# A change to a kernel

A Trainium2 kernel in raw Bass. Each change is traced through the code before it is run; then its result is given, and at the end why.

## The inputs

From the reference program:

~~~python
D_MODEL = 1024
BATCH = 1
SEQ = 512
DEPTH = 2
BLOCK = 128
RET_HEADS = 4
RET_DIM = 128
SB_HEADS = 8
SB_DIM = 64
DIFF_HEADS = 8
DIFF_DIM = 64
REL_BUCKETS = 32
REL_MAX_DIST = 128
D_FF = 2816
CONV_W = 3
ALPHA = (2 * DEPTH) ** 0.25
BETA = (8 * DEPTH) ** -0.25
LN_EPS = 1e-5
ROPE_BASE = 10000.0
RET_W = RET_HEADS * RET_DIM
SB_W = SB_HEADS * SB_DIM
EVEN_IN = 4 * RET_W + 3 * SB_W
EVEN_SPLITS = [RET_W, 2 * RET_W, 3 * RET_W, 4 * RET_W, 4 * RET_W + SB_W, 4 * RET_W + 2 * SB_W]
DIFF_W = DIFF_HEADS * 2 * DIFF_DIM
ODD_IN = 3 * DIFF_W
N_EVEN = (DEPTH + 1) // 2
N_ODD = DEPTH // 2
DEPTH_2 = 1
MEM_LEN = 256
EPS = 1e-6
SSD_INNER = 2 * D_MODEL
SSD_HEAD_DIM = 64
SSD_HEADS = SSD_INNER // SSD_HEAD_DIM
SSD_GROUPS = 4
SSD_HPG = SSD_HEADS // SSD_GROUPS
SSD_STATE = 128
SSD_CONV = 5
SSD_CHUNK = 128
SSD_XBC = SSD_INNER + 2 * SSD_GROUPS * SSD_STATE
ATTN_HEAD_DIM = 64
ATTN_Q_HEADS = D_MODEL // ATTN_HEAD_DIM
ATTN_KV_HEADS = 4
ATTN_WINDOW = 128
ATTN_BLOCK = 128
def setup_inputs(seed=0):
    out = dict(first_inputs(seed))
    for name, value in second_inputs(seed + 1).items():
        if name != "x":
            out[name + "_2"] = value
    return out
def setup_inputs(seed=0):
    import zlib
    import numpy as np
    out = dict(_drawn_inputs(seed))
    spreads = {}
    factors = {'lam_q1': 8.0,
     'lam_q2': 2.918,
     'lam_k2': 4.496,
     'subln_g': 8.0,
     'conv_b': 4.76,
     'norm_mix_g_2': 3.53,
     'conv_b_2': 3.3,
     'ssd_norm_g_2': 5.574,
     'attn_sink_2': 64.0,
     'norm_xattn_g_2': 8.0,
     'norm_mem_g_2': 8.0,
     'norm_ffn_g_2': 4.266,
     'norm_final_g_2': 8.058,
     'd_skip_2': 8.0}
    for name, (base, spread) in spreads.items():
        noise = np.random.default_rng([zlib.crc32(name.encode()), seed]).standard_normal(out[name].shape)
        drawn = base * np.exp(spread * noise) if base else spread * noise
        out[name] = __import__('jax').numpy.asarray(drawn.astype(out[name].dtype))
    for name, factor in factors.items():
        out[name] = (out[name] * factor).astype(out[name].dtype)
    return out
~~~

## The kernel

This version passes the check below. Parts that the changes do not touch are left out, as marked.

~~~python
import math
from contextlib import ExitStack
import numpy as np
import concourse.bass as bass
from concourse import mybir
F32 = mybir.dt.float32
F32R = mybir.dt.float32r
ALU = mybir.AluOpType
ACT = mybir.ActivationFunctionType
AX_X = mybir.AxisListType.X
ds = bass.ds
P = 128
S = 512
CH = S // P
D = 1024
KD = D // P
FF = 2816
KF = FF // P
RET_H, SB_H, DIFF_H = 4, 8, 8
MEM = 256
# ... lines 21 to 25 left out
RING = 4
BLK = 8
# ... lines 28 to 38 left out
UB, TB = {}, {}
_u = _t = 0
for _name, _tiles, _blocks in STAGES:
    UB[_name], TB[_name] = _u, _t
# ... lines 43 to 57 left out
CONST = {}
# ... lines 59 to 63 left out
XH, XL = 0, 8
BIG = 16
RES = 60
TMP = 68
N_SLOTS = 76
HALF = 256
# ... lines 70 to 75 left out
        for start, count, tensor in self.regions:
# ... lines 77 to 80 left out
    def at(self, first, offset, lo=0, hi=S):
# ... lines 82 to 85 left out
class Units:
    def __init__(self, base, i=0, per=0):
        self.base, self.i, self.per = base, i, per
    def __add__(self, k):
        return Units(self.base + k, self.i, self.per)
    @property
    def slot(self):
        return self.base % RING
    @property
    def count(self):
        return self.i * self.per + self.base
    @property
    def in_slot(self):
        return self.i * (self.per // RING) + self.base // RING
class Spare:
    def __init__(self, bank, n):
        self.bank, self.in_bank = bank, n
class PsBank:
    def __init__(self, ps, b):
        self.ps, self.b = ps, b
# ... lines 106 to 108 left out
class Tiles:
    def __init__(self, base, i=0, per=0):
        self.base, self.i, self.per = base, i, per
    def __add__(self, k):
        return Tiles(self.base + k, self.i, self.per)
    @property
    def bank(self):
        return self.base % 2
    @property
    def in_bank(self):
        return self.i * (self.per // 2) + self.base // 2
def ffn_stage_numbers(stage):
    return {"up0": 0, "down0": 0, "up1": 1, "down1": 1, "ffn_in": 2, "ffn_out": 2}[stage]
def build(nc, dram, out):
    ctx = ExitStack()
    with ctx:
        base = (nc.sbuf_base + 63) // 64 * 64
        ctx.enter_context(nc.sbuf_tensor("arena_room", [P, N_SLOTS * S + 16], F32))
        def place(name, first, n, dtype):
            return first, n, nc.alloc_sbuf_tensor_at(name, [P, n, S], dtype, offset=base + first * S * 4)
        A = Slots(place("big", BIG, RES - BIG, F32), place("res_tmp", RES, N_SLOTS - RES, F32))
        AR = Slots(place("x_split", XH, BIG, F32R), place("big_r", BIG, RES - BIG, F32R))
        w_raw = ctx.enter_context(nc.sbuf_tensor("w_raw", [P, RING, BLK * P], F32))
        w_hi = ctx.enter_context(nc.sbuf_tensor("w_hi", [P, RING, BLK * P], F32R))
        w_lo = ctx.enter_context(nc.sbuf_tensor("w_lo", [P, RING, BLK * P], F32R))
        par = ctx.enter_context(nc.sbuf_tensor("par", [P, N_PAR], F32))
        const = ctx.enter_context(nc.sbuf_tensor("const", [P, N_CONST], F32))
        small = ctx.enter_context(nc.sbuf_tensor("small", [P, 128], F32))
        acc = [ctx.enter_context(nc.psum_tensor(f"acc{b}", [P, S], F32)) for b in range(2)]
        ps = ctx.enter_context(nc.psum_tensor("ps", [P, 6, S], F32))
        ident = const[:, CONST["ident"]:CONST["ident"] + P]
# ... lines 140 to 147 left out
        def sem(name):
            return ctx.enter_context(nc.semaphore(name))
        landed = [sem(f"w_landed{i}") for i in range(RING)]
        hi_done, lo_done, units_used = sem("w_hi_done"), sem("w_lo_done"), sem("w_units_used")
        acc += [PsBank(ps, b) for b in (2, 3)]
        acc_free = [sem(f"acc_free{b}") for b in range(4)]
        s = {}
        SHARED = {
# ... lines 156 to 185 left out
            "x_wt": ("d_wt", 96),
# ... lines 187 to 200 left out
        def ev(name):
            name = SHARED.get(name, (name, 0))[0]
            if name not in s:
                s[name] = sem(name)
            return s[name]
        def nth(name, n):
            return n + SHARED[name][1]
# ... lines 208 to 219 left out
        def load_unit(sp, u, wait=True):
            if wait:
                sp.wait_ge(lo_done, (u + (-RING)).count + 1)
            n = u.count
            src = dram["stream"][n] if isinstance(n, int) else dram["stream"][ds(n, 1)].rearrange("a p n -> p (a n)")
            sp.dma_start(w_raw[:, u.slot], src).then_inc(landed[u.slot], 16)
        def split_hi(act, u):
            if isinstance(u.count, int) and u.count >= N_UNITS:
                return
            act.wait_ge(landed[u.slot], 16 * (u.in_slot + 1))
            if u.base >= RING:
                act.wait_ge(units_used, (u + (-RING)).count + 1)
            act.activation(w_hi[:, u.slot], w_raw[:, u.slot], ACT.Copy).then_inc(hi_done, 1)
        def split_lo(dve, u):
            if isinstance(u.count, int) and u.count >= N_UNITS:
                return
            dve.wait_ge(hi_done, u.count + 1)
            dve.tensor_tensor(w_lo[:, u.slot], w_raw[:, u.slot], w_hi[:, u.slot].bitcast(F32),
                              ALU.subtract).then_inc(lo_done, 1)
        def product_tile(pe, u, t, hi, lo, blocks=(8,), n=S, ready=None):
            pe.wait_ge(acc_free[t.bank], t.in_bank + 1)
            a, k, total = acc[t.bank], 0, sum(blocks)
            parts = [slice(at, at + HALF) for at in range(0, n, HALF)]
            for m in blocks:
                pe.wait_ge(lo_done, u.count + 1)
                for b in range(m):
                    if ready is not None:
                        pe.wait_ge(ev(ready[0]), ready[1] + k + 1)
                    wh = w_hi[:, u.slot, b * P:(b + 1) * P]
                    wl = w_lo[:, u.slot, b * P:(b + 1) * P]
                    for w, x in ((wh, hi), (wh, lo), (wl, hi)):
                        for h in parts:
                            mm = pe.matmul(a[:, h], w, AR[:, x + k, h], start=(k == 0 and w is wh and x == hi and h.start == 0),
                                           stop=(k == total - 1 and w is wl), skip_group_check=True)
# ... lines 254 to 259 stand in the diff
            if isinstance(i, int) and 4 * i + j < 4:
                return Tiles(TB[stage] + j) if j < 2 else Spare(j, HEAD[stage])
            return Tiles(TB[stage] + j - 2, i, 4)
        def half_tile(pe, u, t, hi, lo, blocks, h, start=True, free=True, done=False, tail=False,
                      ready=None, between=()):
            if free:
                pe.wait_ge(acc_free[t.bank], t.in_bank + 1)
            a, k, total = acc[t.bank], 0, sum(blocks)
            cols = slice(HALF * h, HALF * h + HALF)
            for n, m in enumerate(blocks):
                pe.wait_ge(lo_done, u.count + 1)
                for b in range(m):
                    if ready is not None:
                        pe.wait_ge(ev(ready[0]), ready[1] + k + 1)
                    wh = w_hi[:, u.slot, b * P:(b + 1) * P]
                    wl = w_lo[:, u.slot, b * P:(b + 1) * P]
                    for w, x in ((wh, hi), (wh, lo), (wl, hi)):
                        mm = pe.matmul(a[:, cols], w, AR[:, x + k, cols], start=(start and k == 0 and w is wh and x == hi),
                                       stop=(k == total - 1 and w is wl), skip_group_check=True)
                    k += 1
                if done:
                    mm.then_inc(units_used, 1)
                elif tail and n == len(blocks) - 1:
                    mm.then_inc(ev("tail_a"), 1)
                if n < len(between):
                    between[n](pe)
                u = u + 1
        def tail_tile(stage, n, h):
            r = TAIL[stage]
            return Tiles(TB[stage] + n + r * h)
        def tail_pe(pe, stage, hi, lo, blocks, c):
            r, per = TAIL[stage], len(blocks)
            norm = [lambda e: ln_sum_pe(e, c, 0, stage), lambda e: ln_var_pe(e, c, 0)]
            for h in range(2):
                for n in range(KD - r, KD):
                    between = norm[n - (KD - r):][:1] if per == 1 else norm
                    half_tile(pe, Units(UB[stage] + per * n), tail_tile(stage, n, h), hi, lo, blocks, h,
                              done=(h == 1), tail=True, between=between if h == 1 else ())
        def head_pe(pe, stage, hi, lo, ready, c, before):
            norm = [lambda e: ln_sum_pe(e, c, 1, before), lambda e: ln_var_pe(e, c, 1)]
            for h in range(2):
                for j in range(4):
                    half_tile(pe, Units(UB[stage] + j), tile_of(stage, j), hi, lo, (8,), h, start=(h == 0), free=(h == 0),
                              done=(h == 1), ready=None if j else (ready[0], ready[1] + KD * h),
                              between=norm[j:j + 1] if h == 0 else ())
            with pe.Fori(1, dict((a, b) for a, b, _ in STAGES)[stage] // 4) as i:
                for j in range(4):
                    product_tile(pe, Units(UB[stage] + j, i, 4), tile_of(stage, j, i), hi, lo)
        def linear_pe(pe, stage, hi, lo, blocks=(8,), n=S, ready=None):
            tiles = dict((a, b) for a, b, _ in STAGES)[stage]
            def body(i, ready=None):
                for j in range(4):
                    product_tile(pe, Units(UB[stage] + j * len(blocks), i, 4 * len(blocks)),
                                 Tiles(TB[stage] + j, i, 4), hi, lo, blocks, n, None if j else ready)
            if ready is None:
                repeat(pe, tiles // 4, body)
            else:
                body(0, ready)
                with pe.Fori(1, tiles // 4) as i:
                    body(i)
        def tile_done(eng, u, units=1):
            eng.wait_ge(units_used, u.count + units)
        def evacuated(eng, t):
            eng.wait_ge(acc_free[t.bank], t.in_bank + 2)
# ... lines 324 to 349 left out
        def ln_rstd_act(act, c, h):
            n, v = LN_HALF[c] + h, ps[:, 1, half(h)]
            act.wait_ge(ev("ln_var"), n + 1)
            act.activation(v, v, ACT.Ln, bias=col("eps"), scale=1.0 / D).then_inc(ev("ln_log"), 1)
            act.wait_ge(ev("ln_log"), n + 1)
            act.activation(v, v, ACT.Exp, scale=-0.5).then_inc(ev("ln_rstd"), 1)
        def ln_hi_act(act, c, h, b, k):
            act.wait_ge(ev("ln_scaled"), KD * (LN_HALF[c] + h) + k + 1)
            act.activation(AR[:, XH + k, half(h)], A[:, RES + k, half(h)], ACT.Identity,
                           bias=col(b, k)).then_inc(ev("x_hi"), 1)
# ... lines 360 to 367 left out
        def ln_lo_dve(dve, c, h, b, k):
            dve.wait_ge(ev("x_hi"), KD * (LN_HALF[c] + h) + KD + k + 1)
            dve.scalar_tensor_tensor(AR[:, XL + k, half(h)], A[:, RES + k, half(h)], col(b, k),
                                     AR[:, XH + k, half(h)].bitcast(F32), ALU.add, ALU.subtract).then_inc(ev("x_lo"), 1)
# ... lines 372 to 391 left out
        def tail_dve(dve, stage, c, g, b):
# ... lines 393 to 401 left out
            def out_half(n, h):
# ... lines 403 to 407 left out
                dve.scalar_tensor_tensor(x, x, ALPHA, acc[t.bank][:, half(h)], ALU.mult, ALU.add).then_inc(acc_free[t.bank], 1)
# ... lines 409 to 463 left out
        def input_act(act):
            for k in range(KD):
                act.wait_ge(ev("x_t"), nth("x_t", k + 1))
                act.activation(AR[:, XH + k], ps[:, k % 6], ACT.Copy).then_inc(ev("x_hi"), 1)
# ... lines 468 to 482 left out
        def even_in_pe(pe):
            def body(i, ready=None):
                for j in range(4):
                    product_tile(pe, Units(UB["even_in"] + j, i, 4), Tiles(TB["even_in"] + j, i, 4), XH, XL,
                                 ready=None if j else ready)
# ... lines 488 to 491 left out
        def even_in_act(act):
# ... lines 493 to 505 left out
            def rest(first, n, func, scale=1.0):
                def body(i):
                    for j in range(4):
# ... lines 509 to 511 left out
                        act.activation(A.at(BIG, 4 * i + (first + j)), acc[t.bank][:], func,
                                       scale=scale).then_inc(acc_free[t.bank], 1)
# ... lines 514 to 519 left out
        def even_in_dve(dve):
            dve.wait_ge(ev("tables_in"), 16)
            for n in range(8):
# ... lines 523 to 526 left out
                dve.tensor_tensor(y, acc[t.bank][:], A[:, COS], ALU.mult).then_inc(acc_free[t.bank], 1)
# ... lines 528 to 592 left out
        def ret_act(act):
            table_of_exp_and_ln(act)
            act.wait_ge(ev("bias_out"), 16)
            for pair in PAIRS:
# ... lines 597 to 612 left out
                for h in pair:
                    act.wait_ge(ev("ret_log"), h + 1)
                    act.activation(q(h), q(h), ACT.Exp, scale=-0.5).then_inc(ev("ret_rstd"), 1)
                for h in pair:
                    act.wait_ge(ev("ret_y"), h + 1)
                    act.activation(AR[:, YH + h], o(h), ACT.Copy).then_inc(ev("y_hi"), 1)
        def ret_dve(dve):
            dve.wait_ge(ev("onehot_in"), 32)
            def weights(h):
                dve.wait_ge(ev("ret_s"), h + 1)
                if h >= 2:
                    dve.wait_ge(ev("ret_o"), h - 1)
                for c in range(CH):
                    dve.tensor_tensor(work(h)[:, OFF[c]:OFF[c] + LEN[c]],
                                      packed(h)[:, OFF[c]:OFF[c] + LEN[c]], A[:, DECAY + h, 0:LEN[c]],
                                      ALU.mult).then_inc(ev("ret_w"), 1)
# ... lines 629 to 653 left out
        def sb_pe(pe):
            def scores(h):
                if h >= 2:
                    pe.wait_ge(ev("sb_a"), h - 1)
                else:
                    pe.wait_ge(ev("ret_rstd"), RET_H)
                r = sb_half(h)
                for c in range(CH):
                    mm = pe.matmul(packed(h)[:, OFF[c]:OFF[c] + LEN[c]],
                                   A[r, SK + h // 2, c * P:(c + 1) * P], A[r, SQ + h // 2, c * P:S],
                                   start=(c < 3), stop=True, skip_group_check=True)
                mm.then_inc(ev("sb_z"), 1)
            def sums(h):
                pe.wait_ge(ev("sb_sp"), h + 1)
                for c in range(CH):
                    for e in range(c, CH):
                        n = LEN[e]
                        at = OFF[c] + LEN[c] - n
                        mm = pe.matmul(packed(h)[:, at:at + n], tri if e == c else negones,
                                       sb_work(h)[:, OFF[e]:OFF[e] + n], start=False, stop=True,
                                       skip_group_check=True)
                mm.then_inc(ev("sb_arg"), 1)
            def values(h):
                pe.wait_ge(ev("sb_a"), h + 1)
                if h % 2 == 0:
                    if h >= 4:
                        pe.wait_ge(ev("y_lo"), RET_H + h // 2 - 1)
                    else:
                        pe.wait_ge(ev("ret_o_sb"), RET_H)
                r = sb_half(h)
                for c in range(CH):
                    mm = pe.matmul(acc[h // 2 % 2][r, c * P:S],
                                   A[:, SV + h // 2, c * P + 64 * (h % 2):c * P + 64 * (h % 2) + 64],
                                   sb_work(h)[:, OFF[c]:OFF[c] + LEN[c]], start=(c == 0), stop=(c == 3),
                                   skip_group_check=True)
                mm.then_inc(ev("sb_o"), 1)
# ... lines 690 to 697 left out
        def sb_act(act):
            def softplus(h):
# ... lines 700 to 709 left out
                act.activation(w, w, ACT.Exp, scale=-1.0).then_inc(ev("sb_exp"), 1)
                act.wait_ge(ev("sb_exp"), h + 1)
                act.activation(w, w, ACT.Ln, bias=1.0).then_inc(ev("sb_log"), 1)
            def weights(h):
                act.wait_ge(ev("sb_neg"), h + 1)
                act.activation(sb_work(h)[:, 0:1280], packed(h)[:, 0:1280], ACT.Exp).then_inc(ev("sb_a"), 1)
            def result(t):
                act.wait_ge(ev("sb_o"), 2 * t + 2)
                act.activation(AR[:, YH + 4 + t], acc[t % 2][:], ACT.Copy).then_inc(ev("y_hi"), 1)
# ... lines 719 to 725 left out
        def sb_dve(dve):
# ... lines 727 to 742 left out
            def result(t):
                dve.wait_ge(ev("y_hi"), RET_H + t + 1)
                dve.tensor_tensor(AR[:, YL + 4 + t], acc[t % 2][:], AR[:, YH + 4 + t].bitcast(F32),
                                  ALU.subtract).then_inc(ev("y_lo"), 1)
# ... lines 747 to 768 left out
        def mixer_out_dve(dve, stage, c, g, b):
            for n in range(KD - TAIL[stage]):
# ... lines 771 to 774 left out
                dve.scalar_tensor_tensor(A[:, RES + n], A[:, RES + n], ALPHA, acc[t.bank][:],
                                         ALU.mult, ALU.add).then_inc(acc_free[t.bank], 1)
# ... lines 777 to 785 left out
        def conv_up_act(act, stage):
            f = ffn_stage_numbers(stage)
            def body(i):
                for q in range(2):
# ... lines 790 to 802 left out
                    act.activation(AR.at(GH, 2 * i + q), prod, ACT.Copy).then_inc(ev("g_hi"), 1)
# ... lines 804 to 806 left out
        def conv_up_dve(dve, stage):
            f = ffn_stage_numbers(stage)
            def body(i):
                for q in range(2):
                    up, gate, act_gate, prod = pair_work(q)
                    for m, x in ((0, up), (1, gate)):
# ... lines 813 to 821 left out
                        dve.scalar_tensor_tensor(x[:, 2:S], a[:, 0:S - 2], col(f"cw{f}", tile), x[:, 2:S],
                                                 ALU.mult, ALU.add).then_inc(acc_free[t.bank], 1)
# ... lines 824 to 835 left out
        def down_pe(pe, stage):
            f = ffn_stage_numbers(stage)
            for j in range(KD - TAIL.get(stage, 0)):
                product_tile(pe, Units(UB[stage] + 3 * j), Tiles(TB[stage] + j), GH, GL, DOWN,
                             ready=None if j else ("g_lo", KF * f))
# ... lines 841 to 972 left out
        def d_stat(it, k, n=1):
# ... lines 974 to 979 left out
        def diff_pe(pe):
            def scores(it):
                h, qt = divmod(it, CH)
                nk = P * (qt + 1)
                if it >= 2:
                    pe.wait_ge(ev("d_max"), 2 * (it - 1))
                else:
                    pe.wait_ge(ev("od_vtok"), nth("od_vtok", 8))
                for p in range(2):
                    r = slice(64 * p, 64 * p + 64)
                    mm = pe.matmul(d_scores(it, p)[:, 0:nk], A[r, DQ + h, qt * P:(qt + 1) * P],
                                   A[r, DK + h, 0:nk], start=True, stop=True)
                mm.then_inc(ev("d_s"), 1)
            def turn(it):
                pe.wait_ge(ev("d_w"), it + 1)
                if it >= 2:
                    pe.wait_ge(ev("d_wt"), it - 1)
                for c in range(it % CH + 1):
                    mm = pe.transpose(ps[:, 4 + it % 2, c * P:(c + 1) * P], d_soft(it, 0)[:, c * P:(c + 1) * P],
                                      ident)
                mm.then_inc(ev("d_t"), 1)
            def values(h, c):
                pe.wait_ge(ev("d_wt"), CH * (h + 1))
                if h >= 2 and c == 0:
                    pe.wait_ge(ev("d_rstd"), h - 1)
                mm = pe.matmul(acc[h % 2][:, c * P:S], A[:, DV + h, c * P:(c + 1) * P],
                               A[:, TMP + 4 * (h % 2) + c, c * P:S], start=(c == 0), stop=(c == 3))
                if c == 3:
                    mm.then_inc(ev("d_o"), 1)
# ... lines 1009 to 1023 left out
        def diff_act(act):
            def softmax(it):
                nk = P * (it % CH + 1)
                for p in range(2):
                    x = d_soft(it, p)[:, 0:nk]
                    act.wait_ge(ev("d_max"), 2 * it + p + 1)
                    act.activation(x, x, ACT.Exp, bias=d_stat(it, 2 + p), scale=-1.0,
                                   accum_out=d_stat(it, 4 + p)).then_inc(ev("d_exp"), 1)
            def turned(it):
                h, qt = divmod(it, CH)
                act.wait_ge(ev("d_t"), it + 1)
                if qt == 0 and h >= 2:
                    act.wait_ge(ev("d_o"), h - 1)
                act.activation(A[:, TMP + 4 * (h % 2):TMP + 4 * (h % 2) + qt + 1, qt * P:(qt + 1) * P],
                               ps[:, 4 + it % 2, 0:P * (qt + 1)].rearrange("p (c n) -> p c n", n=P),
                               ACT.Copy).then_inc(ev("d_wt"), 1)
# ... lines 1040 to 1065 left out
        def diff_dve(dve):
            def biased(it):
                h, qt = divmod(it, CH)
# ... lines 1069 to 1160 left out
        MC = MEM // P
# ... lines 1162 to 1224 left out
        def kv_pe(pe, n):
# ... lines 1226 to 1229 left out
            for k in range(KD):
                wh = w_hi[:, u.slot, k * P:(k + 1) * P]
                wl = w_lo[:, u.slot, k * P:(k + 1) * P]
# ... lines 1233 to 1356 left out
        def conv5_dve(dve, t, count, m, x):
            a = acc[t.bank]
            dve.wait_ge(ev("c5_now"), count + 1)
            for n, j in enumerate((0, 1, 3, 4)):
# ... lines 1361 to 1363 left out
                if n < 3:
                    ins.then_inc(ev("c5_tap"), 1)
                    dve.wait_ge(ev("c5_tap"), 3 * count + n + 1)
                else:
                    ins.then_inc(acc_free[t.bank], 1)
        def bcdt_act(act):
# ... lines 1370 to 1375 left out
            act.activation(d, a, ACT.Abs, bias=par[r, PAR["dtb"]:PAR["dtb"] + 1]).then_inc(ev("s_abs"), 1)
            act.wait_ge(ev("s_abs"), 1)
            act.activation(d, d, ACT.Exp, scale=-1.0).then_inc(ev("s_exp"), 1)
            act.wait_ge(ev("s_exp"), 1)
            act.activation(d, d, ACT.Ln, bias=1.0).then_inc(ev("s_log"), 1)
            act.activation(small[r, 40:41], par[r, PAR["alog"]:PAR["alog"] + 1], ACT.Exp).then_inc(ev("s_a"), 1)
# ... lines 1382 to 1409 left out
        def bcdt_dve(dve):
# ... lines 1411 to 1416 left out
            dve.tensor_scalar(e, a, par[r, PAR["dtb"]:PAR["dtb"] + 1], 0.0, ALU.add,
                              ALU.max).then_inc(acc_free[t.bank], 1)
# ... lines 1419 to 1427 left out
            def running_sums(c):
                dve.tensor_tensor_scan(rows[0:32, FORE[c]:FORE[c] + LEN[c]], A[0:32, ONE_ROWS, 0:LEN[c]],
                                       A[0:32, DA, c * P:S], 0.0, ALU.mult, ALU.add).then_inc(ev("s_rows"), 1)
# ... lines 1431 to 1480 left out
        def ssd_pe(pe):
            def heads(f, j, first=False):
# ... lines 1483 to 1489 left out
                for c in range(CH):
                    pe.wait_ge(ev("s_w"), 8 * f + (2 * c + 3))
                    for b in range(2):
                        pe.matmul(o(b, c * P, S), x(b, c), fore(f, b, c), start=(c == 0), stop=False,
                                  skip_group_check=True)
                    for b in range(2):
                        pe.matmul(o(b, 0, LENB[c]), x(b, c), back(f, b, c),
                                  start=False, stop=(c == 3), skip_group_check=True).then_inc(ev("s_pv"), 1)
# ... lines 1498 to 1533 left out
        def ssd_act(act):
# ... lines 1535 to 1540 left out
            def rstd(g):
                act.wait_ge(ev("s_vsum"), g + 1)
                act.activation(ps[:, 5], ps[:, 5], ACT.Ln, bias=col("eps", 1), scale=1.0 / S).then_inc(ev("s_vlog"), 1)
                act.wait_ge(ev("s_vlog"), g + 1)
                act.activation(ps[:, 5], ps[:, 5], ACT.Exp, scale=-0.5).then_inc(ev("s_vrstd"), 1)
            def highs(g):
                for k in range(4):
                    act.wait_ge(ev("s_bc"), 2 * CH)
                    act.wait_ge(ev("s_vn"), 4 * g + (k + 1))
                    act.activation(AR.at(VH, 4 * g + k), A.at(VL, 4 * g + k), ACT.Copy).then_inc(ev("s_vhi"), 1)
# ... lines 1551 to 1559 left out
            def group(g, first=False):
                for j in range(4):
# ... lines 1562 to 1576 left out
                    act.activation(A[:, VH + f], acc[(tx + 1).bank][:], ACT.Silu).then_inc(acc_free[(tx + 1).bank], 1)
# ... lines 1578 to 1692 left out
        def gated_act(act, stage, first, blocks):
# ... lines 1694 to 1696 left out
            def body(i):
                for j in range(4):
# ... lines 1699 to 1704 left out
                    act.activation(A[:, TMP + j % 2], acc[t.bank][:], ACT.Sigmoid).then_inc(acc_free[t.bank], 1)
# ... lines 1706 to 1710 left out
        def gated_dve(dve, stage, first, blocks):
            per = 1 + len(blocks)
            def body(i):
                for j in range(4):
# ... lines 1715 to 1722 left out
                    if first:
                        dve.tensor_tensor(g, g, acc[(t + 1).bank][:], ALU.mult).then_inc(acc_free[(t + 1).bank], 1)
                        evacuated(dve, t + 1)
                        dve.tensor_tensor(m, m, g, ALU.add).then_inc(ev("mixed"), 1)
                    else:
                        dve.tensor_tensor(m, g, acc[(t + 1).bank][:], ALU.mult).then_inc(acc_free[(t + 1).bank], 1)
# ... lines 1729 to 1736 left out
        def qkv_act(act):
# ... lines 1738 to 1751 left out
            for n in (10, 11):
                u, t = Units(UB["qkv"] + n), Tiles(TB["qkv"] + n)
                tile_done(act, u)
                act.activation(A[:, WQ + n], acc[t.bank][:], ACT.Copy).then_inc(acc_free[t.bank], 1)
                split_hi(act, u + RING)
        def qkv_dve(dve):
            dve.wait_ge(ev("tables_in"), 32)
            for n in range(10):
# ... lines 1760 to 1762 left out
                dve.tensor_tensor(y, acc[t.bank][:], A[:, COS2], ALU.mult).then_inc(acc_free[t.bank], 1)
# ... lines 1764 to 1783 left out
        def w_stat(it, k, n=1):
# ... lines 1785 to 1794 left out
        def win_pe(pe):
            stage_evacuated(pe, "qkv")
            transpose_pe(pe, (WV, WV + 1), CH, "wv_t", "wv_tok")
            def scores(it):
                f, qt = divmod(it, CH)
                first, n = win_keys(qt)
                if it >= 2:
                    pe.wait_ge(ev("w_max"), nth("w_max", 2 * (it - 1)))
                else:
                    pe.wait_ge(ev("wv_tok"), nth("wv_tok", 2))
                    pe.wait_ge(ev("q_rot"), 10)
                for b in range(2):
                    r = slice(64 * b, 64 * b + 64)
                    mm = pe.matmul(ps[:, 2 * (it % 2) + b, 0:n * P], A[r, WQ + f, qt * P:(qt + 1) * P],
                                   A[r, WK + f // 4, first * P:(first + n) * P], start=True, stop=True)
                mm.then_inc(ev("w_s"), 1)
            def turn(it):
                first, n = win_keys(it % CH)
                pe.wait_ge(ev("w_p"), 2 * (it + 1))
                if it >= 1:
                    pe.wait_ge(ev("w_wt"), nth("w_wt", 2 * it))
                for b in range(2):
                    for c in range(n):
                        mm = pe.transpose(ps[:, 4 + b, c * P:(c + 1) * P], w_soft(it, b)[:, c * P:(c + 1) * P], ident)
                mm.then_inc(ev("w_t"), 1)
            def values(f, c):
                pe.wait_ge(ev("w_wt"), nth("w_wt", 8 * (f + 1)))
                if f >= 2 and c == 0:
                    pe.wait_ge(ev("wo_lo"), nth("wo_lo", f - 1))
                for b in range(2):
                    lo, hi = P * max(0, c - 1), P * min(CH, c + 2)
                    v = A[:, WV + f // 4, c * P + 64 * b:c * P + 64 * b + 64]
                    mm = pe.matmul(acc[f % 2][64 * b:64 * b + 64, lo:hi], v, A[:, w_turned(f, b) + c, lo:hi],
                                   start=(c == 0), stop=(c == 3), skip_group_check=True)
                if c == 3:
                    mm.then_inc(ev("w_o"), 1)
# ... lines 1831 to 1839 left out
        def win_act(act):
            transpose_act(act, (WV, WV + 1), CH, "wv_t", "wv_tok")
            table_of_exp_and_ln(act)
            def softmax(it):
                n = P * win_keys(it % CH)[1]
                act.wait_ge(ev("w_neg"), 2 * it + 2)
                for b in range(2):
                    x = w_soft(it, b)[:, 0:n]
                    act.activation(x, x, ACT.Exp, bias=w_stat(it, 2 + b), scale=-1.0,
                                   accum_out=w_stat(it, 4 + b)).then_inc(ev("w_exp"), 1)
                act.wait_ge(ev("w_neg"), 2 * it + 3)
                act.activation(w_stat(it, 6, 2), w_stat(it, 0, 2), ACT.Exp).then_inc(ev("w_exp"), 1)
            def turned(it):
                f, qt = divmod(it, CH)
                first, n = win_keys(qt)
                act.wait_ge(ev("w_t"), nth("w_t", it + 1))
                if qt == 0 and f >= 2:
                    act.wait_ge(ev("w_o"), nth("w_o", f - 1))
                for b in range(2):
                    t = w_turned(f, b) + first
                    act.activation(A[:, t:t + n, qt * P:(qt + 1) * P],
                                   ps[:, 4 + b, 0:n * P].rearrange("p (c n) -> p c n", n=P),
                                   ACT.Copy).then_inc(ev("w_wt"), 1)
            def result(f):
                act.wait_ge(ev("w_o"), nth("w_o", f + 1))
                act.activation(AR[:, WOH + f], acc[f % 2][:], ACT.Copy).then_inc(ev("wo_hi"), 1)
# ... lines 1866 to 1873 left out
        def win_dve(dve):
            dve.tensor_scalar(NEG_SINK, par[:, PAR["sink"]:PAR["sink"] + 16], -1.0, None, ALU.mult).then_inc(ev("w_neg"), 1)
            dve.wait_ge(ev("w_neg"), 1)
            def masked(it):
                f, qt = divmod(it, CH)
# ... lines 1879 to 1903 left out
            def result(f):
                dve.wait_ge(ev("wo_hi"), nth("wo_hi", f + 1))
                dve.tensor_tensor(AR[:, WOL + f], acc[f % 2][:], AR[:, WOH + f].bitcast(F32),
                                  ALU.subtract).then_inc(ev("wo_lo"), 1)
            for it in range(W_ITEMS + 7):
# ... lines 1909 to 1912 left out
                if it >= 10 and it % CH == 2:
                    result(it // CH - 2)
# ... lines 1915 to 1918 left out
        def mix_pe(pe):
            linear_pe(pe, "mix_out", MH, ML, ready=("m_lo", nth("m_lo", 0)))
        def mix_act(act):
            for k in range(KD):
                act.wait_ge(ev("mixed"), k + 1)
                act.activation(AR[:, MH + k], A[:, MIX + k], ACT.Copy).then_inc(ev("m_hi"), 1)
            residual_act(act, "mix_out", 1, "xattn_g")
        def mix_dve(dve):
            for k in range(KD):
                dve.wait_ge(ev("m_hi"), nth("m_hi", k + 1))
                dve.tensor_tensor(AR[:, ML + k], A[:, MIX + k], AR[:, MH + k].bitcast(F32),
                                  ALU.subtract).then_inc(ev("m_lo"), 1)
            dve.wait_ge(ev("x_back"), 16)
            residual_dve(dve, "mix_out", 1, "xattn_g")
        RSTD = TMP + 6
        def residual_act(act, stage, c, g):
            for n in range(KD):
                split_hi(act, Units(UB[stage] + n + RING))
                evacuated(act, Tiles(TB[stage] + n))
                act.activation(AR[:, XH + n], A[:, RES + n], ACT.Identity, bias=0.0,
                               scale=col(g, n)).then_inc(ev("h_hi"), 1)
                square(act, c, RES, n)
        def residual_dve(dve, stage, c, g):
            for n in range(KD):
                u, t = Units(UB[stage] + n), Tiles(TB[stage] + n)
                x = A[:, RES + n]
                tile_done(dve, u)
                dve.tensor_tensor(x, x, acc[t.bank][:], ALU.add).then_inc(acc_free[t.bank], 1)
                split_lo(dve, u + RING)
                evacuated(dve, t)
                dve.wait_ge(ev("h_hi"), nth("h_hi", KD * c + n + 1))
                dve.scalar_tensor_tensor(AR[:, XL + n], x, col(g, n), AR[:, XH + n].bitcast(F32), ALU.mult,
                                         ALU.subtract).then_inc(ev("h_lo"), 1)
                add_square(dve, c, n)
        def factors_act(act, c):
            table_of_exp_and_ln(act)
            act.wait_ge(ev("rms_sum"), nth("rms_sum", c + 1))
            act.activation(ps[:, 2], ps[:, 2], ACT.Ln, bias=col("eps", 1), scale=1.0 / D).then_inc(ev("rms_log"), 1)
            act.wait_ge(ev("rms_log"), nth("rms_log", c + 1))
            act.activation(A[:, RSTD], ps[:, 2], ACT.Exp, scale=-0.5).then_inc(ev("rms_rstd"), 1)
        XQ, XK, XV, XOH, XOL, X_SOFT, X_TURN = 16, 40, 48, 24, 32, TMP, 56
# ... lines 1960 to 1995 stand in the diff
                k, c = divmod(step, MC)
                if h >= 1 and c == 0:
                    pe.wait_ge(ev("xo_lo"), nth("xo_lo", XD * (h - 1) + k + 1))
                mm = pe.matmul(ps[:, 2 + k], A[:, XV + XD * h + k, c * P:(c + 1) * P],
# ... lines 2000 to 2009 stand in the diff
                    pe.wait_ge(ev("kv_back"), nth("kv_back", 16))
                    pe.wait_ge(ev("rms_rstd"), nth("rms_rstd", 2))
                    transpose_pe(pe, range(XV, XV + KD), MC, "xv_t", "xv_tok")
                for it in x_turned(j):
                    turn(it)
                for it in x_scored(j):
                    scores(it)
# ... lines 2017 to 2028 stand in the diff
                act.wait_ge(ev("x_pt"), nth("x_pt", it + 1))
                if qt == 0 and h >= 2:
# ... lines 2031 to 2045 stand in the diff
                    transpose_act(act, range(XV, XV + KD), MC, "xv_t", "xv_tok")
                for it in x_turned(j):
                    turned(it)
                for it in x_scored(j):
                    softmax(it)
# ... lines 2051 to 2070 stand in the diff
                dve.wait_ge(ev("xo_hi"), nth("xo_hi", n + 1))
                dve.tensor_tensor(AR[:, XOL + n], ps[:, 2 + k], AR[:, XOH + n].bitcast(F32),
                                  ALU.subtract).then_inc(ev("xo_lo"), 1)
            def query(j):
                u, t = Units(UB["xq"] + j), Tiles(TB["xq"] + j)
                tile_done(dve, u)
                dve.scalar_tensor_tensor(A[:, XQ + j], acc[t.bank][:], 0.0625, A[:, RSTD], ALU.mult,
# ... lines 2078 to 2086 stand in the diff
                    weights(it)
# ... lines 2088 to 2097 stand in the diff
                    product_tile(pe, Units(UB["ffn_in"] + j, i, 4), Tiles(TB["ffn_in"] + j, i, 4), XH, XL,
                                 ready=None if j else ready)
                    if ready is not None and j == 0:
                        rms_pe(pe, 2)
            body(0, ("h_lo", nth("h_lo", 2 * KD)))
            with pe.Fori(1, 11) as i:
                body(i)
        def ffn_act(act):
            def body(i):
                for q in range(2):
                    gate, _, _, prod = pair_work(q)
                    u, t = Units(UB["ffn_in"] + 2 * q, i, 4), Tiles(TB["ffn_in"] + 2 * q, i, 4)
                    split_hi(act, u + RING)
                    evacuated(act, t)
                    act.activation(gate, gate, ACT.Silu).then_inc(ev("silu"), 1)
                    split_hi(act, u + (1 + RING))
                    act.wait_ge(ev("prod"), 44 + 2 * i + q + 1)
                    act.activation(AR.at(GH, 2 * i + q), prod, ACT.Copy).then_inc(ev("g_hi"), 1)
            factors_act(act, 2)
            repeat(act, 11, body)
        def ffn_dve(dve):
            def body(i):
                for q in range(2):
                    gate, up, _, prod = pair_work(q)
                    u, t = Units(UB["ffn_in"] + 2 * q, i, 4), Tiles(TB["ffn_in"] + 2 * q, i, 4)
                    n = 44 + 2 * i + q
                    tile_done(dve, u)
                    dve.tensor_tensor(gate, acc[t.bank][:], A[:, RSTD], ALU.mult).then_inc(acc_free[t.bank], 1)
                    split_lo(dve, u + RING)
                    tile_done(dve, u + 1)
                    dve.tensor_tensor(up, acc[(t + 1).bank][:], A[:, RSTD], ALU.mult).then_inc(acc_free[(t + 1).bank], 1)
# ... lines 2129 to 2133 left out
                    dve.tensor_tensor(AR.at(GL, 2 * i + q), prod, AR.at(GH, 2 * i + q).bitcast(F32),
# ... lines 2135 to 2178 left out
        def _(sp):
            at = CONST["ident"]
            sp.dma_start(ident, dram["const"][:, at:at + P]).then_inc(ev("x_in0"), 16)
# ... lines 2182 to 2199 left out
        def _(pool):
            pool.dma_start(two_slots(ONEHOT, slice(0, 33)), dram["onehot"]).then_inc(ev("onehot_in"), 16)
# ... lines 2202 to 2241 left out
        def _(dve):
            for b in range(4):
                dve.memset(small[:, 2 + b:3 + b], 0.0).then_inc(acc_free[b], 1)
# ... lines 2245 to 2250 left out
    parts, at = [], 0
# ... lines 2252 to 2263 left out
def pairs(w, axis=-1):
# ... lines 2265 to 2275 left out
    at = np.cumsum([0, 2048, 2048, 1024, 64, 1024, 256, 256, 1024, 1024]).tolist()
# ... lines 2277 to 2292 left out
def par_array(x):
# ... lines 2294 to 2310 left out
    turned = lambda v: np.concatenate([v[..., 2048:], v[..., :2048]], -1)
# ... lines 2312 to 2385 left out
~~~

## The check

Each version is built for the chip and then run in the instruction-level simulator with its race detector on. The run must end, and the outputs must be finite and agree with the reference within bounds. A version can fail by a data race, a semaphore race, a deadlock, NaN or inf, wrong values, a read of memory that it has not written, or a refusal by the build. The simulator fills memory that was never written with NaN and refuses most reads of bytes that still belong to an earlier tile. The race detector takes semaphore waits and drains, with what follows from them, as order. Queue order serves between TensorE's matmuls and transposes, except in the row-tile case below; on another engine it does not order a compute instruction's write after an earlier compute instruction's read, whatever the distance. It also counts as data races, when nothing orders them, two engines on one PSUM bank and 32-partition quadrant, reads included; two matmuls from different row tiles of one tiling mode into one bank and quadrant; and two Pool instructions in which different Q7 cores both read or both write the same 16 partitions, the cores being counted from each operand's start partition. A wait on an engine's compute instruction covers its earlier compute instructions. Most reads of SBUF or PSUM bytes last written under another tensor's name are refused, padding included.

## Change 1, to the kernel above

~~~diff
--- before.py
+++ after.py
@@ -254,6 +254,22 @@
                     k += 1
                 mm.then_inc(units_used, 1)
                 u = u + 1
+        def product_part(pe, u, t, hi, lo, ks, ready=None):
+            if ks[0] == 0:
+                pe.wait_ge(acc_free[t.bank], t.in_bank + 1)
+                pe.wait_ge(lo_done, u.count + 1)
+            for k in ks:
+                if ready is not None:
+                    pe.wait_ge(ev(ready[0]), ready[1] + k + 1)
+                wh = w_hi[:, u.slot, k * P:(k + 1) * P]
+                wl = w_lo[:, u.slot, k * P:(k + 1) * P]
+                for w, x in ((wh, hi), (wh, lo), (wl, hi)):
+                    for h in (slice(0, HALF), slice(HALF, S)):
+                        mm = pe.matmul(acc[t.bank][:, h], w, AR[:, x + k, h],
+                                       start=(k == 0 and w is wh and x == hi and h.start == 0),
+                                       stop=(k == KD - 1 and w is wl), skip_group_check=True)
+            if ks[-1] == KD - 1:
+                mm.then_inc(units_used, 1)
         def tile_of(stage, j, i=0):
             if stage not in HEAD:
                 return Tiles(TB[stage] + j, i, 4)
@@ -1960,36 +1976,46 @@
         X_H = 4
         XD = D // X_H // P
         def x_stat(it, k):
-            c = 64 + 4 * (it % 2) + k
+            c = 64 + 4 * (it % 4) + k
             return small[:, c:c + 1]
+        def x_turn(it):
+            return 4 + it % 2 if it < X_ITEMS - CH else x_score_bank(it)
+        def x_score_bank(it):
+            return it % 2 if it < X_ITEMS - 2 else 4 + it % 2
+        def x_score(it):
+            return ps[:, x_score_bank(it), 0:MEM]
+        def x_soft(it):
+            at = MEM * (it % 2)
+            return A[:, X_SOFT + it // 2 % 2, at:at + MEM]
         X_ITEMS = X_H * CH
-        X_STEPS = KD + 4
         def x_scored(j):
-            return range(2 * (j - 2), 2 * (j - 1)) if 2 <= j < X_ITEMS // 2 + 2 else ()
+            return range(2 * (j - 2), 2 * (j - 1)) if j >= 2 else ()
         def x_turned(j):
             return x_scored(j - 1)
         def x_valued(j):
             return ((j - 5) // 2,) if j >= 5 and j % 2 else ()
+        LAST = range(X_ITEMS - CH, X_ITEMS)
         def xattn_pe(pe):
             def scores(it):
                 h, qt = divmod(it, CH)
                 if qt == 0:
                     evacuated(pe, Tiles(TB["xq"] + XD * h + XD - 1))
-                if it >= 2:
+                if it >= X_ITEMS - 2:
+                    pe.wait_ge(ev("x_wt"), nth("x_wt", it - 3))
+                elif it >= 2:
                     pe.wait_ge(ev("x_exp"), it - 1)
                 else:
                     pe.wait_ge(ev("xv_tok"), nth("xv_tok", KD))
                 for k in range(XD):
-                    mm = pe.matmul(ps[:, it % 2, 0:MEM], A[:, XQ + XD * h + k, qt * P:(qt + 1) * P],
+                    mm = pe.matmul(x_score(it), A[:, XQ + XD * h + k, qt * P:(qt + 1) * P],
                                    A[:, XK + XD * h + k, 0:MEM], start=(k == 0), stop=(k == XD - 1))
                 mm.then_inc(ev("x_s"), 1)
             def turn(it):
                 pe.wait_ge(ev("x_p"), it + 1)
-                if it >= 2:
+                if 2 <= it < X_ITEMS - CH:
                     pe.wait_ge(ev("x_wt"), nth("x_wt", it - 1))
                 for c in range(MC):
-                    mm = pe.transpose(ps[:, 4 + it % 2, c * P:(c + 1) * P],
-                                      A[:, X_SOFT + it % 3, c * P:(c + 1) * P], ident)
+                    mm = pe.transpose(ps[:, x_turn(it), c * P:(c + 1) * P], x_soft(it)[:, c * P:(c + 1) * P], ident)
                 mm.then_inc(ev("x_pt"), 1)
             def values(h, step):
                 pe.wait_ge(ev("x_wt"), nth("x_wt", CH * (h + 1)))
@@ -2000,10 +2026,9 @@
                                A[:, X_TURN + 2 * (h % 2) + c], start=(c == 0), stop=(c == MC - 1))
                 if c == MC - 1:
                     mm.then_inc(ev("x_o"), 1)
-            for j in range(X_STEPS):
-                if j < KD:
-                    product_tile(pe, Units(UB["xq"] + j), Tiles(TB["xq"] + j), XH, XL,
-                                 ready=None if j else ("h_lo", nth("h_lo", 1 * KD)))
+            for j in range(KD):
+                product_tile(pe, Units(UB["xq"] + j), Tiles(TB["xq"] + j), XH, XL,
+                             ready=None if j else ("h_lo", nth("h_lo", 1 * KD)))
                 if j == 0:
                     rms_pe(pe, 1)
                 if j == 1:
@@ -2017,12 +2042,30 @@
                 for h in x_valued(j):
                     for step in range(XD * MC):
                         values(h, step)
+            for it in x_turned(KD):
+                turn(it)
+            for it in LAST:
+                scores(it)
+            t0, t1 = ((Units(UB["xout"] + n), Tiles(TB["xout"] + n), XOH, XOL) for n in range(2))
+            outs = ("xo_lo", nth("xo_lo", 0))
+            product_part(pe, *t0, (0, 1, 2, 3), outs)
+            for step in range(XD * MC):
+                values(X_H - 2, step)
+            for it in LAST:
+                turn(it)
+            product_part(pe, *t1, (0, 1, 2, 3), outs)
+            product_part(pe, *t0, (4, 5), outs)
+            for step in range(XD * MC):
+                values(X_H - 1, step)
+            product_part(pe, *t1, (4, 5), outs)
+            product_part(pe, *t0, (6, 7), outs)
+            product_part(pe, *t1, (6, 7), outs)
         def xattn_act(act):
             def softmax(it):
                 act.wait_ge(ev("x_neg"), it + 1)
-                if it >= 3:
-                    act.wait_ge(ev("x_pt"), nth("x_pt", it - 2))
-                act.activation(A[:, X_SOFT + it % 3, 0:MEM], ps[:, it % 2, 0:MEM], ACT.Exp, bias=x_stat(it, 1),
+                if it >= 4:
+                    act.wait_ge(ev("x_pt"), nth("x_pt", it - 3))
+                act.activation(x_soft(it), x_score(it), ACT.Exp, bias=x_stat(it, 1),
                                accum_out=x_stat(it, 2)).then_inc(ev("x_exp"), 1)
             def turned(it):
                 h, qt = divmod(it, CH)
@@ -2031,15 +2074,14 @@
                     act.wait_ge(ev("x_o"), nth("x_o", XD * (h - 1)))
                 t = X_TURN + 2 * (h % 2)
                 act.activation(A[:, t:t + MC, qt * P:(qt + 1) * P],
-                               ps[:, 4 + it % 2, 0:MEM].rearrange("p (c n) -> p c n", n=P),
+                               ps[:, x_turn(it), 0:MEM].rearrange("p (c n) -> p c n", n=P),
                                ACT.Copy).then_inc(ev("x_wt"), 1)
             def result(h, k):
                 n = XD * h + k
                 act.wait_ge(ev("x_o"), nth("x_o", n + 1))
                 act.activation(AR[:, XOH + n], ps[:, 2 + k], ACT.Copy).then_inc(ev("xo_hi"), 1)
-            for j in range(X_STEPS):
-                if j < KD:
-                    split_hi(act, Units(UB["xq"] + j + RING))
+            for j in range(KD):
+                split_hi(act, Units(UB["xq"] + j + RING))
                 if j == 0:
                     factors_act(act, 1)
                 if j == 1:
@@ -2051,20 +2093,30 @@
                 for h in x_valued(j):
                     for k in range(XD):
                         result(h, k)
+            for it in x_turned(KD):
+                turned(it)
+            for it in LAST:
+                softmax(it)
+            for k in range(XD):
+                result(X_H - 2, k)
+            for it in LAST:
+                turned(it)
+            for k in range(XD):
+                result(X_H - 1, k)
             residual_act(act, "xout", 2, "ffn_g")
         def xattn_dve(dve):
             def maximum(it):
                 dve.wait_ge(ev("x_s"), nth("x_s", it + 1))
-                if it >= 2:
-                    dve.wait_ge(ev("x_p"), it - 1)
-                dve.tensor_reduce(x_stat(it, 0), ps[:, it % 2, 0:MEM], AX_X, ALU.max).then_inc(ev("x_max"), 1)
+                if it >= 4:
+                    dve.wait_ge(ev("x_p"), it - 3)
+                dve.tensor_reduce(x_stat(it, 0), x_score(it), AX_X, ALU.max).then_inc(ev("x_max"), 1)
                 dve.wait_ge(ev("x_max"), it + 1)
                 dve.tensor_scalar(x_stat(it, 1), x_stat(it, 0), -1.0, None, ALU.mult).then_inc(ev("x_neg"), 1)
             def weights(it):
                 dve.wait_ge(ev("x_exp"), it + 1)
                 dve.reciprocal(x_stat(it, 3), x_stat(it, 2)).then_inc(ev("x_recip"), 1)
                 dve.wait_ge(ev("x_recip"), nth("x_recip", it + 1))
-                p = A[:, X_SOFT + it % 3, 0:MEM]
+                p = x_soft(it)
                 dve.tensor_scalar(p, p, x_stat(it, 3), None, ALU.mult).then_inc(ev("x_p"), 1)
             def result(h, k):
                 n = XD * h + k
@@ -2078,9 +2130,8 @@
                                          ALU.mult).then_inc(acc_free[t.bank], 1)
                 split_lo(dve, u + RING)
             dve.wait_ge(ev("rms_rstd"), nth("rms_rstd", 2))
-            for j in range(X_STEPS):
-                if j < KD:
-                    query(j)
+            for j in range(KD):
+                query(j)
                 for it in x_scored(j):
                     maximum(it)
                 for it in x_scored(j):
@@ -2088,10 +2139,18 @@
                 for h in x_valued(j):
                     for k in range(XD):
                         result(h, k)
+            for it in LAST:
+                maximum(it)
+                if it > LAST[0]:
+                    weights(it - 1)
+            weights(LAST[-1])
+            for h in (X_H - 2, X_H - 1):
+                for k in range(XD):
+                    result(h, k)
             residual_dve(dve, "xout", 2, "ffn_g")
         def xout_pe(pe):
-            pe.wait_ge(ev("xo_lo"), nth("xo_lo", KD))
-            linear_pe(pe, "xout", XOH, XOL, ready=("xo_lo", nth("xo_lo", 0)))
+            for n in range(2, KD):
+                product_tile(pe, Units(UB["xout"] + n), Tiles(TB["xout"] + n), XOH, XOL)
         def ffn_pe(pe):
             def body(i, ready=None):
                 for j in range(4):
~~~

### Trace

1. The hunks, in order.
 - `product_part` is new: a slice of one xout tile's k range, touching `acc`, `w_hi`, `w_lo`, `acc_free`, `lo_done`, `units_used`.
 - `x_stat` cycles over four items (small columns 64..79). `x_turn`, `x_score_bank` and `x_soft` choose banks and half slots 68 and 69. `x_scored` loses its upper bound, and `LAST` = 12..15.
 - `scores` and `turn` on PE change waits and banks.
 - The PE, ACT and DVE loops run j = 0..7, then a hand-written tail. The tail mixes in xout tiles 0 and 1.
 - `softmax` waits `x_pt` at it-3, and `maximum` waits `x_p` at it-3.
 - `xout_pe` runs tiles 2..7 without `ready`.

2. Item coverage. `x_scored(2)` = 0,1 and `x_scored(7)` = 10,11. `x_turned(3)` = 0,1, `x_turned(7)` = 8,9, and `x_turned(KD)` = 10,11. `x_valued` gives head 0 at j = 5 and head 1 at j = 7. The tail adds scores 12..15, turns 10..15 and heads 2 and 3. Each item and head occurs once on PE, ACT and DVE, so semaphore totals are as before. `LAST` follows `X_ITEMS`, and the helpers read `X_ITEMS` only when called. All three loops using `X_STEPS` are replaced.

3. Score banks: is any bank overwritten early? Items 12 and 13 use banks 0 and 1 and wait `x_exp` 11 and 12, so exp(10) and exp(11) are done; each follows its maximum through `x_neg`. Items 14 and 15 use banks 4 and 5. Their wait `nth("x_wt", it - 3)` is 11 and 12, which means turned(10) has left bank 4 and turned(11) bank 5. Both waits match the last reader of the bank.

4. Turn banks. `turn(12..15)` writes banks 0, 1, 4, 5, the bank each item's own scores came from, and skips the `x_wt` wait. The readers of those scores are `maximum(it)` and `softmax(it)`. `pe.wait_ge(ev("x_p"), it + 1)` follows weights(it), which follows `x_exp`, which follows `x_neg`. So both reads are over. `turned(it)` reads the same bank after `x_pt`. Neighbours such as scores(15) and turned(10) sit on different banks. The transposes accumulate nothing, so a cleared bank's bits harm no group there.

5. Soft buffers: `x_soft(it)` is slot 68 + it//2%2, columns 256*(it%2), a period of four: item 4 is slot 68 column 0 again, and item 15 shares with 11. ACT waits `x_pt` >= it-3, so turn(it-4) has read it; that turn followed weights(it-4), covering the DVE write too. For it = 4 the value is 1 and for it = 15 it is 12, issued on PE before scores(12). Offset 256 plus 256 columns stays inside S = 512.

6. Statistics: could DVE overwrite a column that ACT still reads? `maximum(it)` waits `x_p` >= it-3, i.e. weights(it-4). That covers the DVE reads of columns 0, 2 and 3, and through `x_exp` the ACT read of column 1. ACT writes column 2 after `x_neg` of the same item, hence after that wait. The highest column is 64+12+3 = 79, inside the 128 of `small`. Part of the layout of `small` is left out; the printed uses of `w_stat` and `d_stat` belong to earlier stages, and no printed line shows a value kept in columns 72..79 across this stage.

7. Turned weights and values. Head 2 uses slots 56 and 57, head 3 uses 58 and 59. `turned(8)` waits `x_o` 2 (head 0 read), and `turned(12)` waits `x_o` 4 (head 1 read). `values(2)` waits `x_wt` 12, with `xo_lo` 3 and 4 for its two banks; `values(3)` waits `x_wt` 16, with `xo_lo` 5 and 6. DVE is the last reader of banks 2 and 3, after ACT's `xo_hi`, so PE never meets a reader there, nor do ACT and DVE meet each other.

8. Interleaved xout tiles: do two open groups disturb each other? t0 and t1 have consecutive `base`, so `bank` differs and they lie in `acc[0]` and `acc[1]`. The PSUM page of the Trainium skill says a first matmul clears bits over its whole 2 KiB bank only, so neither start flag touches the other. Within a tile the start is only k = 0, first half; the second half then finds cleared bits and overwrites, and the later parts accumulate. `values` matmuls between parts go to ps banks 2 and 3. All sums are complete: k 0..3, 4..5, 6..7.

9. Weights and counters. xq has eight one-block units, so `u + RING` in j = 4..7 splits xout units 0..3; `product_part` waits `lo_done` at k = 0 and both slots remain held, since a later split of the slot waits `units_used`. t0 finishes before t1 in PE order, so `units_used` rises in unit order. `acc_free` for t0 and t1 needs xq tiles 6 and 7 evacuated, done by `query(6)` and `query(7)`. In `xout_pe`, tile 2 waits for residual's evacuation of tile 0. It needs no `xo_lo` wait, because PE already waited for the eighth at k = 7.

10. Deadlock over the tail? PE: turn 10, 11 need `x_p` 11, 12, given by DVE at j = 7. Scores 12..15 need `x_exp` 12 and turned(10, 11), the first things in ACT's tail. t0's k 0..3 needs `xo_lo` 4, given by DVE at j = 7. `values(2)` needs `x_wt` 12, and `xo_lo` 3 and 4, which t0's k 0..3 has already waited for. Then turn(12..15) needs weights(12..15).
 DVE runs max 12, max 13, w 12, max 14, w 13, max 15, w 14, w 15, each needing scores already issued and ACT softmax. ACT runs softmax 12..15, whose `x_pt` waits reach at most 12, then result(2), which needs `x_o` 6, already queued before turn(12) on PE. It then runs turned(12..15).
 t0's k 4, 5 needs `xo_lo` 6: DVE result(2) after w 15, with ACT's `xo_hi` earlier. `values(3)` needs `x_wt` 16. Result(3) then gives `xo_lo` 8. Every wait points to earlier work and no ring closes.

11. Start of residual. ACT and DVE enter `residual_*` after result(3). Their first tile waits `units_used` of t0, which needs `xo_lo` 8, hence all values and all turns. The lines of `square` and `add_square` are left out, but any scratch in TMP they touch is free of PE, ACT and DVE readers by then. `rms_pe(pe, 2)` starts after xout, when bank 2 is drained by `xo_lo` 7.

12. Legality. Every new PSUM access is by PE, ACT or DVE, fp32, within one bank (256 columns). `x_soft` stays under tensor `res_tmp`, written by ACT before DVE and PE read it. The generator unpacks into two tuples that match `product_part`'s arguments.

13. Weighing. No fault appears in order, banks, counts or values. The riskiest new access is scores(14) into bank 4, recently a turn bank; `nth("x_wt", it - 3)` = 11 closes it. Next is turn(12) into bank 0, closed by `x_p` 13. The residue of doubt is the hidden layout of `small` columns 72..79. The forecast is that the version will pass.

Verdict before the run: it passes the check (chance of passing: 91 in 100).

### Result

The version passed the check. It also gave the right result on a Trainium2 chip.

## Why change 1 passed

A near version failed with a data race:

~~~text
PsumBankConflict: PSUM bank conflict (core 0): DVE READ(ps) and the earlier PE WRITE(ps) both use PSUM bank 2, partitions 0-31, and nothing orders them: the earlier instruction is PE instruction #16508 and engine DVE is only synchronized with PE instructions through #16504.
Prior Instruction I-12587 :  PE Matmult out=[dt.float32@ps_set+256:[[3072, 128], [1, 256]]] in=[dt.float32@big_49_set+15872:[[22528, 128], [1, 256]], dt.float32@big_49_set+3840:[[22528, 128], [1, 128]]] start_tensor_calc=False stop_tensor_calc=True tile_size=(128, 128) tile_position=(0, 0)  update:S[d_s]++1
[cut]
~~~

From that version to this one:

~~~diff
--- before.py
+++ after.py
@@ -1979,7 +1979,10 @@
             c = 64 + 4 * (it % 4) + k
             return small[:, c:c + 1]
+        def x_turn(it):
+            return 4 + it % 2 if it < X_ITEMS - CH else x_score_bank(it)
+        def x_score_bank(it):
+            return it % 2 if it < X_ITEMS - 2 else 4 + it % 2
         def x_score(it):
-            at = MEM * (it // 2 % 2)
-            return ps[:, it % 2, at:at + MEM]
+            return ps[:, x_score_bank(it), 0:MEM]
         def x_soft(it):
             at = MEM * (it % 2)
@@ -1998,6 +2001,8 @@
                 if qt == 0:
                     evacuated(pe, Tiles(TB["xq"] + XD * h + XD - 1))
-                if it >= 4:
-                    pe.wait_ge(ev("x_exp"), it - 3)
+                if it >= X_ITEMS - 2:
+                    pe.wait_ge(ev("x_wt"), nth("x_wt", it - 3))
+                elif it >= 2:
+                    pe.wait_ge(ev("x_exp"), it - 1)
                 else:
                     pe.wait_ge(ev("xv_tok"), nth("xv_tok", KD))
@@ -2008,9 +2013,8 @@
             def turn(it):
                 pe.wait_ge(ev("x_p"), it + 1)
-                if it >= 2:
+                if 2 <= it < X_ITEMS - CH:
                     pe.wait_ge(ev("x_wt"), nth("x_wt", it - 1))
                 for c in range(MC):
-                    mm = pe.transpose(ps[:, 4 + it % 2, c * P:(c + 1) * P],
-                                      x_soft(it)[:, c * P:(c + 1) * P], ident)
+                    mm = pe.transpose(ps[:, x_turn(it), c * P:(c + 1) * P], x_soft(it)[:, c * P:(c + 1) * P], ident)
                 mm.then_inc(ev("x_pt"), 1)
             def values(h, step):
@@ -2071,5 +2075,5 @@
                 t = X_TURN + 2 * (h % 2)
                 act.activation(A[:, t:t + MC, qt * P:(qt + 1) * P],
-                               ps[:, 4 + it % 2, 0:MEM].rearrange("p (c n) -> p c n", n=P),
+                               ps[:, x_turn(it), 0:MEM].rearrange("p (c n) -> p c n", n=P),
                                ACT.Copy).then_inc(ev("x_wt"), 1)
             def result(h, k):
~~~

The easiest place to break was `scores(14)`. PE issues all four scores of `LAST` ahead of the head 2 values, while DVE and ACT are still reading items 12 and 13. Here `x_score_bank` gives items 12 to 15 banks 0, 1, 4 and 5 of `ps`. `nth("x_wt", it - 3)` then holds items 14 and 15 until turned(10) and turned(11) have emptied banks 4 and 5. Items 12 and 13 wait for exp(10) and exp(11) through `x_exp` 11 and 12.

The near version used `ps[:, it % 2, at:at + MEM]` with `at = MEM * (it // 2 % 2)` and waited `x_exp` for `it - 3`. Its items 12 and 14 shared one bank in different halves, and `scores(14)` waited only for exp(10).

The message fits. The write begins at column 256 of `ps`, and its operands sit at slot 47 (`XK + 7`) and slot 23 column 256 (`XQ + 7`, qt 2), which is the last matmul of `scores(14)`. The DVE read is likely `maximum(12)`; the message does not name it.

The rule is bank and quadrant, not address. The message states it, and the PSUM page agrees: disjoint columns of one bank still collide. The chip run of this version gave the right result; the near version on a chip is not run.

The trace in hindsight. The forecast was right. Step 3 decided it: `x_wt` 11 and 12 cover turned(10) and turned(11), and `x_exp` 11 and 12 cover exp(10) and exp(11). Step 13 named `scores(14)` as the riskiest access, the very matmul at which the near version failed. It gave the old turn readers as the danger; the move away from item 12's bank, which the near version lacked, is implied by step 3's bank list.

Step 6 rested on left-out layout of `small`, step 9 on the left-out `STAGES` order, and step 11 on left-out `square`, `add_square` and `rms_pe`. The pass shows no fault there in this run.

To carry over. When more score tiles are put in flight in PSUM, check each new write against every engine still reading any part of the same bank and quadrant; separate column halves do not separate them.
